# A change to a kernel

A Trainium2 kernel in Tile. Each change is traced through the code before it is run; then its result is given, and at the end why.

## The inputs

From the reference program:

~~~python
D_MODEL = 1024
BATCH = 1
SEQ = 256
DEPTH = 1
N_META = 16
GRID_W = 64
DN_HEADS = 4
DN_HEAD_DIM = 128
DN_WIDTH = DN_HEADS * DN_HEAD_DIM
DN_CHUNK = 64
CONV_W = 5
AT_Q_HEADS = 8
AT_KV_HEADS = 2
AT_HEAD_DIM = 64
AT_WIDTH = AT_Q_HEADS * AT_HEAD_DIM
AT_KV_WIDTH = AT_KV_HEADS * AT_HEAD_DIM
Q_BLOCK = 128
ROPE_THETA = 10000.0
ROPE_AXIS_DIM = AT_HEAD_DIM // 2
D_FF = 4 * D_MODEL
EPS = 1e-6
MIX_WIDTH = DN_WIDTH + AT_WIDTH
IN_SIZES = (DN_WIDTH, DN_WIDTH, DN_WIDTH, DN_WIDTH, 2 * DN_HEADS, 2 * DN_HEADS, AT_WIDTH, AT_KV_WIDTH, AT_KV_WIDTH)
IN_COLS = 4 * DN_WIDTH + 4 * DN_HEADS + AT_WIDTH + 2 * AT_KV_WIDTH
DEPTH_2 = 2
N_A_LAYERS = max(1, DEPTH_2 // 2)
N_B_LAYERS = DEPTH_2 - N_A_LAYERS
A_HEADS = D_MODEL // 128
A_HEAD_DIM = 64
A_V_DIM = 2 * A_HEAD_DIM
A_QK_WIDTH = A_HEADS * 2 * A_HEAD_DIM
A_V_WIDTH = A_HEADS * A_V_DIM
LAMBDA_INIT_BASE = 0.8
LAMBDA_INIT_AMP = 0.6
LAMBDA_INIT_RATE = 0.3
ROPE_THETA_2 = 500000.0
ROT_DIM = A_HEAD_DIM // 4
def setup_inputs(seed=0):
    out = dict(first_inputs(seed))
    for name, value in second_inputs(seed + 1).items():
        if name != "x":
            out[name + "_2"] = value
    return out
def setup_inputs(seed=0):
    import zlib
    import numpy as np
    out = dict(_drawn_inputs(seed))
    spreads = {}
    factors = {'dn_out_norm': 2.982,
     'q_norm': 8.0,
     'k_norm': 8.0,
     'norm_mix_post': 3.178,
     'norm_mlp_pre': 3.674,
     'norm_mlp_post': 3.456,
     'a_lambda_q2_2': 8.0,
     'a_lambda_k2_2': 8.0,
     'a_subln_g_2': 4.716,
     'kv_norm_g_2': 5.83,
     'mix_pre_g_2': 3.784,
     'mix_post_g_2': 3.576,
     'ffn_pre_g_2': 3.168,
     'ffn_post_g_2': 4.707,
     'a_lambda_q1_2': 64.0,
     'a_lambda_k1_2': 8.0}
    for name, (base, spread) in spreads.items():
        noise = np.random.default_rng([zlib.crc32(name.encode()), seed]).standard_normal(out[name].shape)
        drawn = base * np.exp(spread * noise) if base else spread * noise
        out[name] = __import__('jax').numpy.asarray(drawn.astype(out[name].dtype))
    for name, factor in factors.items():
        out[name] = (out[name] * factor).astype(out[name].dtype)
    return out
~~~

## The kernel

This version passes the check below. Parts that the changes do not touch are left out, as marked.

~~~python
from contextlib import ExitStack, contextmanager
import numpy as np
import concourse.bass as bass
import concourse.tile as tile
from concourse import mybir
F32 = mybir.dt.float32
F32R = mybir.dt.float32r
BF16 = mybir.dt.bfloat16
AF = mybir.ActivationFunctionType
ALU = mybir.AluOpType
AX = mybir.AxisListType
PSUM = bass.MemoryType.PSUM
NOSYNC = mybir.DependencyInfo(mybir.DependencyClass.NoSync, mybir.DependencyReason.DATA)
LNEXP, SILU = "natural_log_exp_and_others", "silu_and_others"
P = 128
NM = 16
NR = 256
NT = NM + NR
KT = 8
DH = 4
NEG = -1.0e30
EPS = 1e-6
LEVELS = (1, 2, 4, 8, 16, 32, 64)
UNIT = 1024
def _pack(c):
    off, at = {}, 0
    for k, v in c.items():
        off[k] = (at, v.shape[1])
        at += v.shape[1]
    return np.ascontiguousarray(np.concatenate([np.asarray(v) for v in c.values()], 1)), off
def _constants():
# ... lines 32 to 36 left out
    mix = {
# ... lines 38 to 40 left out
        "off": 1.0 - eye, "pick": np.tile(np.arange(7) == 3, (P, 1)) * 1.0,
# ... lines 42 to 48 left out
    rows, cols = np.divmod(np.arange(NR), 64)
# ... lines 50 to 71 left out
    return packs
def _stationary(w, rows=None, cols=None):
    w = np.asarray(w)
    if rows is not None:
        w = w[rows]
    if cols is not None:
        w = w[:, cols]
    k, m = w.shape
    t = w.reshape(k // P, P, m // P, P).transpose(1, 2, 0, 3).reshape(P, -1, UNIT)
    return np.ascontiguousarray(t.transpose(1, 0, 2))
def _moving(w):
    w = np.asarray(w)
    k, m = w.shape
    t = w.reshape(k // P, P, m // 512, 512).transpose(1, 2, 0, 3).reshape(P, -1, UNIT)
    return np.ascontiguousarray(t.transpose(1, 0, 2))
_GAINS = ["norm_mix_pre", "norm_mix_post", "norm_mlp_pre", "norm_mlp_post", "mix_pre_0", "mix_post_0",
          "ffn_pre_0", "ffn_post_0", "kv_norm", "mix_pre_1", "mix_post_1", "ffn_pre_1", "ffn_post_1"]
def _vectors(I):
# ... lines 90 to 96 left out
    c["qn"] = np.tile(I["q_norm"][0], 2)[:, None]
    c["kn"] = np.tile(I["k_norm"][0], 2)[:, None]
    c["dno"] = I["dn_out_norm"][0][:, None]
    c["sub"] = I["a_subln_g_2"][0][:, None]
    c["alog"] = np.broadcast_to(I["a_log"][0].reshape(1, 8), (P, 8))
    c["dtb"] = np.broadcast_to(I["dt_bias"][0].reshape(1, 8), (P, 8))
    for n, k in (("lq", "q"), ("lk", "k")):
        v = np.stack([I[f"a_lambda_{k}1_2"][0], I[f"a_lambda_{k}2_2"][0]], 1)
        c[n] = np.concatenate([v, np.zeros_like(v)], 0)
    return _pack(c)
def _prepare(I):
    I = {k: np.asarray(v) for k, v in I.items()}
    packs = _constants()
    packs["vecs"] = _vectors(I)
    h = np.concatenate([I["meta_tokens"], I["x"][0]], 0)
    w_in = I["w_in"][0]
    dn, at0 = np.arange(512), 2048 + 16
    pair = np.concatenate([np.concatenate([np.arange(64) + 64 * j, np.arange(64) + 64 * (4 + j)]) for j in range(4)])
    cols = np.concatenate([512 + dn, dn, 1024 + dn, at0 + 512 + np.arange(256), at0 + pair, 1536 + dn])
    qkv, kv, bq = I["a_w_qkv_2"][0], I["kv_w_2"], I["b_w_q_2"][0]
    inter = lambda n, w: np.concatenate([np.concatenate([np.arange(P) + P * j, w + np.arange(P) + P * j]) for j in range(n)])
    A = {
        "hT": np.ascontiguousarray(h.T.reshape(KT, P, NT).transpose(1, 0, 2)),
        "w_ba": np.ascontiguousarray(w_in[:, 2048:2064].reshape(KT, P, 16).transpose(1, 0, 2).reshape(P, 128)),
        "w_in": _stationary(w_in, cols=cols),
        "w_out_a": _stationary(I["w_out"][0], rows=512 + pair), "w_out_d": _stationary(I["w_out"][0], rows=dn),
        "w_up": _stationary(I["w_up"][0]), "w_down": _stationary(I["w_down"][0]),
        "w_qk": _stationary(qkv, cols=inter(KT, 1024)), "w_v": _moving(qkv[:, 2048:]),
        "w_o": _stationary(I["a_w_o_2"][0]),
        "kv_v": _moving(kv[:, 1024:]),
        "kq": _stationary(np.concatenate([kv[:, :1024], bq], 1), cols=inter(KT, 1024)),
        "b_o": _stationary(I["b_w_o_2"][0]),
    }
    for l in (0, 1):
        A[f"gu{l}"] = _stationary(I["ffn_w_gate_up_2"][l], cols=inter(22, 2816))
        A[f"fd{l}"] = _stationary(I["ffn_w_down_2"][l])
    A.update({n: p for n, (p, _) in packs.items()})
    return A, {n: o for n, (_, o) in packs.items()}
class _Feed:
    def __init__(self, b, names):
        self.b = b
        self.todo = [(n, u) for n in names for u in range(b.I[n].shape[0])]
        self.loaded, self.parts = [], None
        self.at = UNIT
        self.count = 0
    def load(self):
        b = self.b
        if self.todo:
            name, u = self.todo.pop(0)
            raw = b.wraw.tile([P, UNIT], F32, tag="raw", name="raw")
            b.nc.sync.dma_start(raw, b.I[name][u])
            self.loaded.append(raw)
    def take(self, n):
        b = self.b
        if self.at == UNIT:
            self.load()
            raw = self.loaded.pop(0)
            hi = b.wsp.tile([P, UNIT], F32R, tag="whi", name="whi")
            lo = b.wsp.tile([P, UNIT], F32R, tag="wlo", name="wlo")
            b.nc.scalar.copy(hi, raw)
            self.count += 1
            eng = b.nc.gpsimd if b.share and self.count % b.share == 0 else b.nc.vector
            eng.tensor_sub(lo, raw, hi.bitcast(F32))
            self.parts = (hi, lo)
            self.at = 0
        at = self.at
        self.at += n
        return tuple(t[:, at:at + n] for t in self.parts)
class _Net:
    def __init__(self, ctx, tc, I, off, names):
        self.tc, self.nc, self.I, self.off = tc, tc.nc, I, off
        pool = lambda n, bufs, **k: ctx.enter_context(tc.tile_pool(name=n, bufs=bufs, **k))
        self.cp = pool("cp", 1)
        self.wraw = pool("wraw", 4)
        self.wsp = pool("wsp", 3)
        self.pacc = pool("pacc", 2, space=PSUM)
        self.x = self.cp.tile([P, KT, NT], F32, name="x")
        self.share = 0
        self.tabs = {}
        self.since = []
        self.hold = None
        self.load(self.cp, "vecs")
        self.feed = _Feed(self, names)
        for j in range(0, KT, 2):
            self.nc.sync.dma_start(self.x[:, j:j + 2], I["hT"][:, j:j + 2])
            if j < 4:
                self.feed.load()
        self.load(self.cp, "c_base")
        self.table(LNEXP)
    def load(self, pool, name):
        t = pool.tile([P, self.I[name].shape[1]], F32, name=name)
        self.nc.sync.dma_start(t, self.I[name])
        for k, (a, w) in self.off[name].items():
            self.tabs[k] = t[:, a:a + w]
    def c(self, n):
        return self.tabs[n]
    def v(self, n, j=0):
        return self.tabs[n][:, j:j + 1]
    @contextmanager
    def stage(self, name, bufs, banks, alias={}):
        tc = self.tc
        with tc.tile_pool(name=name, bufs=1) as sb, tc.tile_pool(name=name + "_ps", bufs=1, space=PSUM) as ps:
            self.sb, self.ps, self.bufs, self.banks, self.alias = sb, ps, bufs, banks, alias
            yield sb
    def t(self, tag, n=NR, dt=F32):
        tag = self.alias.get(tag, tag)
        w, bufs = self.bufs[tag]
        return self.sb.tile([P, w], dt, tag=tag, name=tag, bufs=bufs)[:, :n]
    def pt(self, tag, n=512):
        return self.ps.tile([P, 512], F32, tag=tag, name=tag, bufs=self.banks[tag])[:, :n]
    def one(self, n, name):
        return self.sb.tile([P, n], F32, name=name)
    def acc(self):
        return self.pacc.tile([P, 512], F32, tag="acc", name="acc")
    def pair(self, n=NR, tag="pair"):
        t = self.t(tag, 2 * n, F32R)
        return t[:, :n], t[:, n:]
    def table(self, name):
        ins = self.nc.scalar.preload_act_table_set(name)
        for i in self.since:
            self.tc.add_manual_dep(ins.ins, i.ins.name, NOSYNC, reason="table set")
        self.since, self.loaded = [], ins
    def act(self, out, src, fn, **k):
        with self.tc.issue_after(self.loaded.ins):
            self.since.append(self.nc.scalar.activation(out, src, fn, **k))
    def mm(self, out, l, r, start=True, stop=True):
        return self.nc.tensor.matmul(out, l, r, start=start, stop=stop)
    def mm3(self, out, w, a, start, stop):
        (wh, wl), (ah, al) = w, a
        i = self.mm(out, wh, ah, start, False)
        if start and self.hold is not None:
            self.tc.add_manual_dep(i.ins, self.hold.ins.name, NOSYNC, reason="kept for later")
        self.mm(out, wh, al, False, False)
        self.mm(out, wl, ah, False, stop)
    def project(self, feed, acts, n):
        out = self.acc()[:, :n]
        for k, a in enumerate(acts):
            self.mm3(out, feed.take(P), a, k == 0, k == len(acts) - 1)
        return out
    def split(self, hi, lo, src):
        self.nc.scalar.copy(hi, src)
        self.nc.vector.tensor_sub(lo, src, hi.bitcast(F32))
    def transpose(self, out, src):
        n = src.shape[0]
        self.nc.tensor.transpose(out, src, self.c("ident")[:n, :n])
    def rsqrt(self, ss, n, d, out=None, tags=("ln", "y0", "vv")):
        V, S = self.nc.vector, self.nc.scalar
        parts = ss.shape[0]
        ln, y, v = (self.t(t, n)[:parts] for t in tags)
        r = ln if out is None else out
        self.act(ln, ss, AF.Ln, bias=self.c("eps")[:parts], scale=1.0 / d)
        S.activation(v, ss, AF.Identity, bias=self.c("eps")[:parts], scale=1.0 / d)
        self.act(y, ln, AF.Exp, scale=-0.5)
        S.activation(ln, y, AF.Square)
        V.scalar_tensor_tensor(ln, ln, -0.5, v, ALU.mult, ALU.mult)
        V.scalar_tensor_tensor(r, ln, 1.5, y, ALU.add, ALU.mult)
        return r
    def total(self, sq, n, w="ones", tag=None):
        ps = self.pt(tag or ("tot" if "tot" in self.banks else "dn"), n)
        self.mm(ps, self.c(w), sq)
        return ps
    def squares(self, ss, j, src, n):
        if j == 0:
            self.nc.scalar.activation(ss, src, AF.Square)
        else:
            sq = self.t("sq", n)
            self.nc.scalar.activation(sq, src, AF.Square)
            self.nc.vector.tensor_add(ss, ss, sq)
    def norm_in(self, gains, tok):
        nc = self.nc
        n = tok.stop - tok.start
        outs = [[self.pair(n) for _ in range(KT)] for _ in gains]
        ss = self.t("ss", n)
        for j in range(KT):
            xj = self.x[:, j, tok]
            for g, o in zip(gains, outs):
                hi, lo = o[j]
                nc.scalar.activation(hi, xj, AF.Copy, scale=self.v(g, j))
                nc.vector.scalar_tensor_tensor(lo, xj, self.v(g, j), hi.bitcast(F32), ALU.mult, ALU.subtract)
            self.squares(ss, j, xj, n)
        r = self.cp.tile([P, NT], F32, tag="r", name="r", bufs=1)[:, :n]
        self.rsqrt(self.total(ss, n), n, 1024, out=r)
        return outs, r
    def residual(self, feed, acts, gain, scale=None, part=None):
        nc = self.nc
        tok = slice(NM, NT)
        ms = [self.t("m", 2 * NR) for _ in range(KT // 2)]
        m = [ms[j // 2][:, j % 2 * NR:(j % 2 + 1) * NR] for j in range(KT)]
        ss = self.t("ss", NR)
        for j in range(KT):
            ps = self.project(feed, acts, NR)
            if part is not None:
                nc.vector.tensor_add(m[j], ps, part[j])
            elif scale is not None:
                nc.vector.tensor_mul(m[j], ps, scale)
            else:
                nc.scalar.copy(m[j], ps)
            self.squares(ss, j, m[j], NR)
        r = self.rsqrt(self.total(ss, NR), NR, 1024)
        for j in range(KT):
            t = self.t("mr")
            nc.vector.scalar_tensor_tensor(t, m[j], self.v(gain, j), r, ALU.mult, ALU.mult)
            nc.vector.tensor_add(self.x[:, j, tok], self.x[:, j, tok], t)
    NORM = {"ss": (NT, 1), "sq": (NT, 2), "ln": (NT, 2), "y0": (NT, 2), "vv": (NT, 2),
            "m": (512, 4), "mr": (NR, 2)}
    def mix(self, feed):
        bufs = dict(self.NORM, pair=(2 * NT, 8), apair=(512, 4), cs=(NT, 4), cy=(NT, 2), dn=(512, 26), sx=(512, 10), mt=(P, 6),
                    az=(NT, 3), ash=(NT, 1), aq=(NT, 2), pr=(NT, 3), pts=(3 * P, 2), mx=(1, 4), sm=(1, 4))
        del bufs["m"]
        with self.stage("mix", bufs, {"dn": 2, "sc": 1, "as": 1, "apt": 1, "apo": 1}, {"m": "dn", "prm": "pair"}) as sb:
            self.load(sb, "c_mix")
            self.share = 2
            self._mix(feed, sb)
            self.share = 0
    def _mix(self, feed, sb):
        nc = self.nc
        V, S, G = nc.vector, nc.scalar, nc.gpsimd
        tiles = ((0, NM), (NM, P), (NM + P, P))
        dn = lambda: self.t("dn", 512)
        (a,), r = self.norm_in(["norm_mix_pre"], slice(0, NT))
        areal = [(h[:, NM:], l[:, NM:]) for h, l in a]
        wba = self.one(P, "wba")
        nc.sync.dma_start(wba, self.I["w_ba"])
        wbh = sb.tile([P, P], F32R, name="wbh")
        wbl = sb.tile([P, P], F32R, name="wbl")
        self.split(wbh, wbl, wba)
        lv = {}
        for s in LEVELS:
            lv[s] = sb.tile([P, 2, P], BF16, name=f"lev{s}")
        src = [dn() for _ in range(4)]
        for q in range(4):
            w = min(512, 256 * len(LEVELS) - 512 * q)
            nc.sync.dma_start(src[q][:, :w], self.I["c_lev"][:, 512 * q:512 * q + w])
            for e in range(w // 256):
                G.tensor_copy(lv[LEVELS[2 * q + e]].rearrange("p d f -> p (d f)"), src[q][:, 256 * e:256 * (e + 1)])
        pads = []
        for q in range(2):
# ... lines 334 to 337 left out
        def conv_tile(n, cj, out):
            ps = self.project(feed, a, NT)
            pad = pads[n % 2]
            V.tensor_mul(pad[:, 2:NT + 2], ps, r)
            y = self.t("cy", NT)
            w = lambda q: self.v("conv", cj * 5 + q)
            V.tensor_scalar(y, pad[:, 0:NT], w(0), None, ALU.mult)
            for q in range(1, 5):
                V.scalar_tensor_tensor(y, pad[:, q:q + NT], w(q), y, ALU.mult, ALU.add)
            self.act(out, y, AF.Silu)
            return out
        self.table(SILU)
        kT = sb.tile([P, DH, NT], F32, name="kT")
        qT = sb.tile([P, DH, NT], F32, name="qT")
# ... lines 352 to 355 left out
        vs = [conv_tile(j, 8 + j, self.t("cs", NT)) for j in range(DH)]
# ... lines 357 to 380 left out
        self.act(e, t0, AF.Exp, scale=-1.0)
# ... lines 382 to 391 left out
        pt = psg[:, 32:56].rearrange("p (t f) -> p t f", t=3)
# ... lines 393 to 406 left out
        def norms(srcs, n, d):
            ps = self.pt("dn")[:DH, :n]
            for h in range(DH):
                self.mm(ps, self.c("pick")[:, 3 - h:7 - h], srcs[h], h == 0, h == DH - 1)
            return self.rsqrt(ps, n, d)
        def spread(rs, h, n):
            ps = self.pt("dn", n)
            self.mm(ps, self.c("ident")[:DH, h:h + 1].to_broadcast([DH, P]), rs)
            return ps
        for src, c in ((kT, 1.0), (qT, float(P) ** -0.5)):
# ... lines 417 to 426 left out
        H = [slice(h * P, (h + 1) * P) for h in range(DH)]
        def natural(src, t):
            o, n = tiles[t]
            ps = self.pt("dn")
            for h in range(DH):
                self.transpose(ps[:n, H[h]], src(h)[:, o:o + n])
            d = dn()
            S.copy(d[:n], ps[:n])
            return d
        QE, PT, LT, T, U, X, size = {}, {}, {}, {}, {}, {}, {}
        kk, qk = {}, {}
# ... lines 438 to 448 left out
            V.tensor_mul(v8(kk), v8(ps), row(self.c("off")[:n, :n], n, n, 8))
# ... lines 450 to 467 left out
                V.tensor_mul(h4(kk[t]), h4(ps), row(self.c("off"), P, P))
# ... lines 469 to 522 left out
        sx = lambda: self.t("sx", 512)
# ... lines 524 to 536 left out
        def scan(pairs, tag, last):
            R = {}
# ... lines 539 to 570 left out
        KD = {}
# ... lines 572 to 577 left out
        vn = [natural(lambda h: vs[h], t) for t in range(3)]
# ... lines 579 to 593 left out
        self.table(SILU)
        sz = []
        for j in range(DH):
            ps = self.project(feed, areal, NR)
            z = self.t("cs", NR)
            V.tensor_mul(z, ps, r[:, NM:])
            self.act(z, z, AF.Silu)
            sz.append(z)
        self.table(LNEXP)
        part = []
        for j in range(KT):
            if j % 2 == 0:
                pm = self.t("prm", 512)
            part.append(pm[:, j % 2 * NR:(j % 2 + 1) * NR])
            S.copy(part[j], self.project(feed, axial, NR))
        self.hold = None
        o4 = lambda tl, t: tl[:, :, t * P:(t + 1) * P]
        od = qT[:, :, :NR]
        sq = [dn()[:, :NR] for h in range(DH)]
        for d, t in second:
            ps = self.pt("dn")
# ... lines 615 to 618 left out
        for h in range(DH):
            S.activation(sq[h], od[:, h], AF.Square)
        rs = norms(sq, NR, P)
        delta = []
        for h in range(DH):
            V.scalar_tensor_tensor(sz[h], sz[h], self.c("dno"), od[:, h], ALU.mult, ALU.mult)
            V.tensor_mul(od[:, h], sz[h], spread(rs, h, NR))
            delta.append(self.pair(tag="dn"))
            self.split(*delta[-1], od[:, h])
        self.residual(feed, delta, "norm_mix_post", part=part)
    def axial(self, feed, a, areal, r, tiles):
        nc = self.nc
        V, S, G = nc.vector, nc.scalar, nc.gpsimd
        swap = [(p + 16) % 32 for p in range(32)]
        def heads(n, gain, tok, keep):
            acts, rr = (a, r) if n == NT else (areal, r[:, NM:])
            z = self.t("az", n)
            V.tensor_mul(z, self.project(feed, acts, n), rr)
            sq = self.t("sq", n)
            S.activation(sq, z, AF.Square)
            rs = self.rsqrt(self.total(sq, n, "bones", "as"), n, 64)
            V.scalar_tensor_tensor(z, z, self.c(gain), rs, ALU.mult, ALU.mult)
            sh = self.t("ash", n)
            V.stream_shuffle(sh, z, swap)
            V.tensor_mul(keep, z, self.c("cosa")[:, tok])
            G.tensor_mul(sh, sh, self.c("sina")[:, tok])
            V.tensor_add(keep, keep, sh)
            return keep
        ak = heads(NT, "kn", slice(0, NT), self.one(NT, "ak"))
        avz = self.t("az", NT)
        V.tensor_mul(avz, self.project(feed, a, NT), r)
        av = self.one(3 * P, "avn")
        ps = self.pt("apt")
        for t, (o, n) in enumerate(tiles):
            self.transpose(ps[:n, t * P:(t + 1) * P], avz[:, o:o + n])
        S.copy(av[:NM, 0:P], ps[:NM, 0:P])
        S.copy(av[:, P:3 * P], ps[:, P:3 * P])
        out = []
        for j in range(4):
            aq = heads(NR, "qn", slice(NM, NT), self.t("aq"))
            po = self.pt("apo")
            for kv in range(2):
                hp = slice(kv * 64, kv * 64 + 64)
                for qt in range(2):
                    o = po[hp, qt * P:(qt + 1) * P]
                    ps = self.pt("as", NT)
                    self.mm(ps, aq[hp, qt * P:(qt + 1) * P], ak[hp])
                    mx, sm = self.t("mx", 1), self.t("sm", 1)
                    V.tensor_reduce(mx, ps, AX.X, ALU.max)
                    V.tensor_scalar(mx, mx, -0.125, None, ALU.mult)
                    pr = self.t("pr", NT)
                    self.act(pr, ps, AF.Exp, bias=mx, scale=0.125, accum_out=sm)
                    V.reciprocal(sm, sm)
                    V.tensor_scalar(pr, pr, sm, None, ALU.mult)
                    pt = self.pt("apt")
                    self.transpose(pt[:, :P], pr[:, NM:NM + P])
                    self.transpose(pt[:, P:2 * P], pr[:, NM + P:])
                    self.transpose(pt[:NM, 2 * P:3 * P], pr[:, :NM])
                    sa = self.t("pts", 3 * P)
                    S.copy(sa[:, :2 * P], pt[:, :2 * P])
                    V.tensor_copy(sa[:NM, 2 * P:], pt[:NM, 2 * P:3 * P])
                    self.mm(o, av[:, P + kv * 64:P + kv * 64 + 64], sa[:, :P], True, False)
                    self.mm(o, av[:, 2 * P + kv * 64:2 * P + kv * 64 + 64], sa[:, P:2 * P], False, False)
                    self.mm(o, av[:NM, kv * 64:kv * 64 + 64], sa[:NM, 2 * P:], False, True)
            z = self.t("az")
            S.copy(z, po[:, :NR])
            out.append(self.pair(tag="apair"))
            self.split(*out[-1], z)
        return out
    def mlp(self, feed):
        nc = self.nc
        with self.stage("mlp", dict(self.NORM, pair=(512, 40), h=(NR, 2)), {"tot": 2}):
            (a,), r = self.norm_in(["norm_mlp_pre"], slice(NM, NT))
            r2 = self.one(NR, "r2")
            nc.vector.tensor_mul(r2, r, r)
            hid = []
            for j in range(32):
                ps = self.project(feed, a, NR)
                h = self.t("h")
                nc.scalar.activation(h, ps, AF.Relu)
                nc.vector.tensor_mul(h, h, h)
                hid.append(self.pair())
                self.split(*hid[-1], h)
            self.residual(feed, hid, "norm_mlp_post", r2)
    def swiglu(self, feed, l):
        nc = self.nc
        with self.stage(f"ffn{l}", dict(self.NORM, pair=(512, 30), h=(NR, 2), gt=(NR, 2)), {"tot": 2}):
            (a,), r = self.norm_in([f"ffn_pre_{l}"], slice(NM, NT))
            self.table(SILU)
            hid = []
            for j in range(22):
                pg = self.project(feed, a, NR)
                t = self.t("gt")
                nc.vector.tensor_mul(t, pg, r)
                self.act(t, t, AF.Silu)
                pu = self.project(feed, a, NR)
                h = self.t("h")
                nc.vector.tensor_mul(h, pu, t)
                hid.append(self.pair())
                self.split(*hid[-1], h)
            self.table(LNEXP)
            self.residual(feed, hid, f"ffn_post_{l}", r)
    def values(self, feed, a, r):
        nc = self.nc
        psr = self.pt("tot")
        for t in range(2):
            self.mm(psr[:, t:t + 1], r[0:1, t * P:(t + 1) * P], self.c("ones")[0:1, 0:1])
        rc = self.one(2, "rcol")
        nc.vector.tensor_copy(rc, psr[:, 0:2])
        out = [[self.t("vn", 512) for cb in range(2)] for t in range(2)]
        for cb in range(2):
            ps = [self.acc(), self.acc()]
            for k in range(KT):
                wh, wl = feed.take(512)
                for t in range(2):
                    ah, al = (p[:, t * P:(t + 1) * P] for p in a[k])
                    self.mm(ps[t], ah, wh, k == 0, False)
                    self.mm(ps[t], al, wh, False, False)
                    self.mm(ps[t], ah, wl, False, k == KT - 1)
            for t in range(2):
                nc.scalar.activation(out[t][cb], ps[t], AF.Copy, scale=rc[:, t:t + 1])
        return out
    def diff(self, feed):
        bufs = dict(self.NORM, pair=(512, 8), hp=(512, 8), vn=(512, 4), qk=(NR, 6), dsh=(NR, 2), dp=(3 * P, 6),
                    dat=(3 * P, 2), of=(NR, 2), dmx=(4, 4), dsm=(4, 4))
        with self.stage("diff", bufs, {"ds": 3, "dpt": 1, "do": 1, "tot": 1}) as sb:
            self.load(sb, "c_diff")
            self._diff(feed, sb)
    def _diff(self, feed, sb):
        nc = self.nc
        V, S, G = nc.vector, nc.scalar, nc.gpsimd
        (a,), r = self.norm_in(["mix_pre_0"], slice(NM, NT))
        idb = self.idb = self.cp.tile([P, P], BF16, name="idb")
        ngb = sb.tile([P, P], BF16, name="ngb")
        V.tensor_copy(idb, self.c("ident"))
        V.tensor_copy(ngb, self.c("negb"))
        lam, nlam, g8 = self.one(2, "lam"), self.one(1, "nlam"), self.one(1, "g8")
        V.tensor_mul(lam, self.c("lq"), self.c("lk"))
        ps = self.pt("tot", 2)
        self.mm(ps, self.c("ones"), lam)
        self.act(lam, ps, AF.Exp)
        V.tensor_sub(nlam, lam[:, 1:2], lam[:, 0:1])
        V.tensor_scalar(nlam, nlam, -0.2, None, ALU.add)
        V.tensor_scalar(g8, self.c("sub"), 0.8, None, ALU.mult)
        cr, sr = self.one(NR, "cr"), self.one(NR, "sr")
        V.tensor_mul(cr, self.c("cosd"), r)
        V.tensor_mul(sr, self.c("sind"), r)
        swap = [p ^ 8 if p < 16 else p for p in range(32)]
        def rot():
            ps = self.project(feed, a, NR)
            o, sh = self.t("qk"), self.t("dsh")
            V.tensor_mul(o, ps, cr)
            V.stream_shuffle(sh, ps, swap)
            G.tensor_mul(sh, sh, sr)
            G.tensor_add(o, o, sh)
            return o
        v = self.values(feed, a, r)
        hl = []
        for j in range(KT):
            q, k = rot(), rot()
            pt = self.pt("dpt")
            sc = [self.pt("ds") for _ in range(2)]
            mx, sm = self.t("dmx", 4), self.t("dsm", 4)
            pr = [self.t("dp", 3 * P) for _ in range(2)]
            for e in range(2):
                hp = slice(e * 64, e * 64 + 64)
                for qt in range(2):
                    o, n, i = qt * P, P * (qt + 1), 2 * qt + e
                    s = sc[e][:, o:o + n]
                    self.mm(s, q[hp, o:o + P], k[hp, :n], True, False)
                    self.mm(s[:, n - P:], idb, ngb, False, True)
                    V.tensor_reduce(mx[:, i:i + 1], s, AX.X, ALU.max)
            V.tensor_scalar(mx, mx, -0.125, None, ALU.mult)
            for e in range(2):
                for qt in range(2):
                    o, n, i = qt * P, P * (qt + 1), 2 * qt + e
                    self.act(pr[e][:, o:o + n], sc[e][:, o:o + n], AF.Exp, bias=mx[:, i:i + 1], scale=0.125,
                             accum_out=sm[:, i:i + 1])
            V.reciprocal(sm, sm)
# ... lines 798 to 810 left out
            self.mm(po[:, P:], v[1][cb][:, o:o + P], at[:, 2 * P:], False, True)
            of, sq = self.t("of"), self.t("sq")
            V.tensor_copy(of, po)
            S.activation(sq, of, AF.Square)
            rs = self.rsqrt(self.total(sq, NR), NR, P)
            V.scalar_tensor_tensor(of, of, g8, rs, ALU.mult, ALU.mult)
            hl.append(self.pair(tag="hp"))
            self.split(*hl[-1], of)
        self.residual(feed, hl, "mix_post_0")
    def stick(self, feed):
        bufs = dict(self.NORM, pair=(512, 16), hp=(512, 8), vn=(512, 4), qk=(NR, 6), zz=(3 * P, 3), sl=(3 * P, 3),
                    sp=(3 * P, 3), sat=(3 * P, 3), of=(NR, 2))
        with self.stage("stick", bufs, {"sz": 2, "sc": 2, "so": 1, "tot": 1}) as sb:
            self.load(sb, "c_stick")
            self._stick(feed, sb)
    def _stick(self, feed, sb):
        nc = self.nc
        V, S, G = nc.vector, nc.scalar, nc.gpsimd
        (ak, aq), r = self.norm_in(["kv_norm", "mix_pre_1"], slice(NM, NT))
        ngs = sb.tile([P, P], BF16, name="ngs")
        V.tensor_copy(ngs, self.c("negs"))
        v = self.values(feed, ak, r)
        hl = []
        for j in range(KT):
            k, q = self.t("qk"), self.t("qk")
            V.tensor_mul(k, self.project(feed, ak, NR), r)
            V.scalar_tensor_tensor(q, self.project(feed, aq, NR), 0.125, r, ALU.mult, ALU.mult)
            po = self.pt("so")
            for e in range(2):
                hp = slice(e * 64, e * 64 + 64)
                zt = self.pt("sz", 3 * P)
                self.mm(zt[:, :NR], k[hp, :P], q[hp])
                self.mm(zt[:, NR:], k[hp, P:], q[hp, P:])
                z, L, sp = self.t("zz", 3 * P), self.t("sl", 3 * P), self.t("sp", 3 * P)
                S.copy(z, zt)
                S.activation(L, z, AF.Abs)
                self.act(L, L, AF.Exp, scale=-1.0)
                self.act(L, L, AF.Ln, bias=self.c("one"))
                V.scalar_tensor_tensor(sp, z, 0.0, L, ALU.max, ALU.add)
                for o in (0, 2 * P):
                    G.tensor_mul(sp[:, o:o + P], sp[:, o:o + P], self.c("strict"))
                ct = self.pt("sc", 3 * P)
                self.mm(ct[:, :NR], self.c("ntrib"), sp[:, :NR], True, False)
                self.mm(ct[:, P:NR], self.c("nones"), sp[:, NR:], False, False)
                self.mm(ct[:, :P], self.idb, ngs, False, True)
                self.mm(ct[:, NR:], self.c("ntrib"), sp[:, NR:], True, False)
                self.mm(ct[:, NR:], self.idb, ngs, False, True)
                at = self.t("sat", 3 * P)
                V.tensor_add(at, z, ct)
                self.act(at, at, AF.Exp)
                cb, o = divmod((2 * j + e) * 64, 512)
                self.mm(po[hp, :NR], v[0][cb][:, o:o + 64], at[:, :NR], True, False)
                self.mm(po[hp, P:NR], v[1][cb][:, o:o + 64], at[:, NR:], False, True)
            of = self.t("of")
            V.tensor_copy(of, po[:, :NR])
            hl.append(self.pair(tag="hp"))
            self.split(*hl[-1], of)
        self.residual(feed, hl, "mix_post_1")
_ORDER = ["w_in", "w_out_a", "w_out_d", "w_up", "w_down", "w_v", "w_qk", "w_o", "gu0", "fd0", "kv_v", "kq", "b_o", "gu1", "fd1"]
def program(tc, I, out, off):
    with ExitStack() as ctx:
        b = _Net(ctx, tc, I, off, _ORDER)
        feed = b.feed
        b.mix(feed)
        b.mlp(feed)
        b.diff(feed)
        b.swiglu(feed, 0)
        b.stick(feed)
        b.swiglu(feed, 1)
        b.nc.sync.dma_start(out, b.x[:, :, NM:])
def kernel(**inputs):
    import concourse.bacc as bacc
    from concourse.bass_utils import run_bass_kernel_spmd
    arrays, off = _prepare(inputs)
    nc = bacc.Bacc("TRN2", target_bir_lowering=False, num_devices=1)
    aps = {n: nc.dram_tensor(n, a.shape, mybir.dt.from_np(a.dtype), kind="ExternalInput").ap() for n, a in arrays.items()}
    out = nc.dram_tensor("out", (P, KT, NR), F32, kind="ExternalOutput").ap()
    with tile.TileContext(nc) as tc:
        program(tc, aps, out, off)
    r = run_bass_kernel_spmd(nc, [arrays], core_ids=[0])
    return np.ascontiguousarray(r.results[0]["out"].transpose(2, 1, 0).reshape(1, NR, KT * P))
~~~

## The check

Each version is built for the chip and then run in the instruction-level simulator with its race detector on. The run must end, and the outputs must be finite and agree with the reference within bounds. A version can fail by a data race, a semaphore race, a deadlock, NaN or inf, wrong values, a read of memory that it has not written, or a refusal by the build. The simulator fills memory that was never written with NaN and refuses most reads of bytes that still belong to an earlier tile. Tile gives a tile its slot at its first write; tiles of one tag take their slots in the order in which the code first writes them, while other ready work may be reordered; a deadlock over slots is found when the kernel is built.

## Change 1, to the kernel above

~~~diff
--- before.py
+++ after.py
@@ -114,7 +114,7 @@
     pair = np.concatenate([np.concatenate([np.arange(64) + 64 * j, np.arange(64) + 64 * (4 + j)]) for j in range(4)])
     cols = np.concatenate([512 + dn, dn, 1024 + dn, at0 + 512 + np.arange(256), at0 + pair, 1536 + dn])
     qkv, kv, bq = I["a_w_qkv_2"][0], I["kv_w_2"], I["b_w_q_2"][0]
-    inter = lambda n, w: np.concatenate([np.concatenate([np.arange(P) + P * j, w + np.arange(P) + P * j]) for j in range(n)])
+    inter = lambda n, w, b=P: np.concatenate([np.concatenate([np.arange(b) + b * j, w + np.arange(b) + b * j]) for j in range(n)])
     A = {
         "hT": np.ascontiguousarray(h.T.reshape(KT, P, NT).transpose(1, 0, 2)),
         "w_ba": np.ascontiguousarray(w_in[:, 2048:2064].reshape(KT, P, 16).transpose(1, 0, 2).reshape(P, 128)),
@@ -124,7 +124,7 @@
         "w_qk": _stationary(qkv, cols=inter(KT, 1024)), "w_v": _moving(qkv[:, 2048:]),
         "w_o": _stationary(I["a_w_o_2"][0]),
         "kv_v": _moving(kv[:, 1024:]),
-        "kq": _stationary(np.concatenate([kv[:, :1024], bq], 1), cols=inter(KT, 1024)),
+        "kq": _stationary(np.concatenate([kv[:, :1024], bq], 1), cols=inter(KT // 2, 1024, 2 * P)),
         "b_o": _stationary(I["b_w_o_2"][0]),
     }
     for l in (0, 1):
@@ -135,7 +135,7 @@
 class _Feed:
     def __init__(self, b, names):
         self.b = b
-        self.todo = [(n, u) for n in names for u in range(b.I[n].shape[0])]
+        self.todo = [(n, u) for n, *cut in names for u in range(b.I[n].shape[0])[slice(*cut) if cut else slice(None)]]
         self.loaded, self.parts = [], None
         self.at = UNIT
         self.count = 0
@@ -163,8 +163,8 @@
         self.at += n
         return tuple(t[:, at:at + n] for t in self.parts)
 class _Net:
-    def __init__(self, ctx, tc, I, off, names):
-        self.tc, self.nc, self.I, self.off = tc, tc.nc, I, off
+    def __init__(self, ctx, tc, I, out, off, names):
+        self.tc, self.nc, self.I, self.out, self.off = tc, tc.nc, I, out, off
         pool = lambda n, bufs, **k: ctx.enter_context(tc.tile_pool(name=n, bufs=bufs, **k))
         self.cp = pool("cp", 1)
         self.wraw = pool("wraw", 4)
@@ -175,6 +175,7 @@
         self.tabs = {}
         self.since = []
         self.hold = None
+        self.ready, self.entry = [], None
         self.load(self.cp, "vecs")
         self.feed = _Feed(self, names)
         for j in range(0, KT, 2):
@@ -229,6 +230,8 @@
         self.mm(out, wh, al, False, False)
         self.mm(out, wl, ah, False, stop)
     def project(self, feed, acts, n):
+        if self.ready:
+            return self.ready.pop(0)
         out = self.acc()[:, :n]
         for k, a in enumerate(acts):
             self.mm3(out, feed.take(P), a, k == 0, k == len(acts) - 1)
@@ -255,55 +258,96 @@
         ps = self.pt(tag or ("tot" if "tot" in self.banks else "dn"), n)
         self.mm(ps, self.c(w), sq)
         return ps
-    def squares(self, ss, j, src, n):
+    def squares(self, ss, j, src, n, eng=None):
         if j == 0:
             self.nc.scalar.activation(ss, src, AF.Square)
         else:
             sq = self.t("sq", n)
             self.nc.scalar.activation(sq, src, AF.Square)
-            self.nc.vector.tensor_add(ss, ss, sq)
-    def norm_in(self, gains, tok):
-        nc = self.nc
+            (eng or self.nc.vector).tensor_add(ss, ss, sq)
+    def scaled(self, gain, src, n, pair):
+        hi, lo = pair
+        self.nc.scalar.activation(hi, src, AF.Copy, scale=gain)
+        self.nc.vector.scalar_tensor_tensor(lo, src, gain, hi.bitcast(F32), ALU.mult, ALU.subtract)
+        return pair
+    def inner(self, n):
+        t = self.cp.tile([P, 2 * NT], F32R, tag="a", name="a", bufs=KT)
+        return t[:, :n], t[:, n:2 * n]
+    def norm_in(self, gain, tok):
         n = tok.stop - tok.start
-        outs = [[self.pair(n) for _ in range(KT)] for _ in gains]
+        if self.entry is not None:
+            entry, self.entry = self.entry, None
+            return entry
         ss = self.t("ss", n)
+        out = []
         for j in range(KT):
             xj = self.x[:, j, tok]
-            for g, o in zip(gains, outs):
-                hi, lo = o[j]
-                nc.scalar.activation(hi, xj, AF.Copy, scale=self.v(g, j))
-                nc.vector.scalar_tensor_tensor(lo, xj, self.v(g, j), hi.bitcast(F32), ALU.mult, ALU.subtract)
+            out.append(self.scaled(self.v(gain, j), xj, n, self.inner(n)))
             self.squares(ss, j, xj, n)
         r = self.cp.tile([P, NT], F32, tag="r", name="r", bufs=1)[:, :n]
-        self.rsqrt(self.total(ss, n), n, 1024, out=r)
-        return outs, r
-    def residual(self, feed, acts, gain, scale=None, part=None):
+        return out, self.rsqrt(self.total(ss, n), n, 1024, out=r)
+    def residual(self, feed, acts, gain, scale=None, part=None, nxt=None, bank="lin"):
         nc = self.nc
+        V = nc.vector
         tok = slice(NM, NT)
+        nxt = nxt if len(feed.todo) + len(feed.loaded) > len(acts) else None
         ms = [self.t("m", 2 * NR) for _ in range(KT // 2)]
         m = [ms[j // 2][:, j % 2 * NR:(j % 2 + 1) * NR] for j in range(KT)]
         ss = self.t("ss", NR)
+        lin = []
+        if nxt:
+            gg = self.cp.tile([P, KT], F32, tag="gg", name="gg", bufs=1)
+            V.tensor_mul(gg, self.c(gain), self.c(nxt))
+            for j in range(KT):
+                lin.append([self.t("lin", 2 * NR, F32R) for _ in range(2)])
+                self.scaled(self.v(nxt, j), self.x[:, j, tok], NR, [t[:, :NR] for t in lin[j]])
         for j in range(KT):
             ps = self.project(feed, acts, NR)
             if part is not None:
-                nc.vector.tensor_add(m[j], ps, part[j])
+                V.tensor_add(m[j], ps, part[j])
             elif scale is not None:
-                nc.vector.tensor_mul(m[j], ps, scale)
+                V.tensor_mul(m[j], ps, scale)
             else:
                 nc.scalar.copy(m[j], ps)
             self.squares(ss, j, m[j], NR)
+            if nxt:
+                self.scaled(gg[:, j:j + 1], m[j], NR, [t[:, NR:] for t in lin[j]])
+        both = []
+        if nxt:
+            both = [self.pt(bank, 2 * NR) for _ in range(2)]
+            w = [[feed.take(P) for _ in range(KT)] for _ in range(2)]
+            for k0, k1 in ((0, KT - 1), (KT - 1, KT)):
+                for i in range(2):
+                    for k in range(k0, k1):
+                        self.mm3(both[i], w[i][k], lin[k], k == 0, k == KT - 1)
         r = self.rsqrt(self.total(ss, NR), NR, 1024)
+        ss = self.t("ss", NR)
+        pairs = []
         for j in range(KT):
-            t = self.t("mr")
-            nc.vector.scalar_tensor_tensor(t, m[j], self.v(gain, j), r, ALU.mult, ALU.mult)
-            nc.vector.tensor_add(self.x[:, j, tok], self.x[:, j, tok], t)
+            t, xj = self.t("mr"), self.x[:, j, tok]
+            V.scalar_tensor_tensor(t, m[j], self.v(gain, j), r, ALU.mult, ALU.mult)
+            V.tensor_add(xj, xj, t)
+            if nxt:
+                pairs.append(self.scaled(self.v(nxt, j), xj, NR, self.inner(NR)))
+                self.squares(ss, j, xj, NR, nc.gpsimd)
+            else:
+                nc.sync.dma_start(self.out[:, j], xj)
+        if nxt:
+            for ps in both:
+                t = self.cp.tile([P, NR], F32, tag="ready", name="ready", bufs=2)
+                V.tensor_mul(t, ps[:, NR:], r)
+                V.tensor_add(t, t, ps[:, :NR])
+                self.ready.append(t)
+            rn = self.cp.tile([P, NT], F32, tag="r", name="r", bufs=1)[:, :NR]
+            self.entry = pairs, self.rsqrt(self.total(ss, NR), NR, 1024, out=rn)
     NORM = {"ss": (NT, 1), "sq": (NT, 2), "ln": (NT, 2), "y0": (NT, 2), "vv": (NT, 2),
-            "m": (512, 4), "mr": (NR, 2)}
+            "m": (512, 4), "mr": (NR, 2), "lin": (512, 16)}
     def mix(self, feed):
-        bufs = dict(self.NORM, pair=(2 * NT, 8), apair=(512, 4), cs=(NT, 4), cy=(NT, 2), dn=(512, 26), sx=(512, 10), mt=(P, 6),
+        bufs = dict(self.NORM, apair=(512, 4), cs=(NT, 4), cy=(NT, 2), dn=(512, 26), sx=(512, 10), mt=(P, 6),
                     az=(NT, 3), ash=(NT, 1), aq=(NT, 2), pr=(NT, 3), pts=(3 * P, 2), mx=(1, 4), sm=(1, 4))
-        del bufs["m"]
-        with self.stage("mix", bufs, {"dn": 2, "sc": 1, "as": 1, "apt": 1, "apo": 1}, {"m": "dn", "prm": "pair"}) as sb:
+        for n in ("m", "lin", "mr"):
+            del bufs[n]
+        with self.stage("mix", bufs, {"dn": 2, "sc": 1, "as": 1, "apt": 1, "apo": 1}, {"m": "dn", "lin": "dn", "mr": "cy"}) as sb:
             self.load(sb, "c_mix")
             self.share = 2
             self._mix(feed, sb)
@@ -313,7 +357,7 @@
         V, S, G = nc.vector, nc.scalar, nc.gpsimd
         tiles = ((0, NM), (NM, P), (NM + P, P))
         dn = lambda: self.t("dn", 512)
-        (a,), r = self.norm_in(["norm_mix_pre"], slice(0, NT))
+        a, r = self.norm_in("norm_mix_pre", slice(0, NT))
         areal = [(h[:, NM:], l[:, NM:]) for h, l in a]
         wba = self.one(P, "wba")
         nc.sync.dma_start(wba, self.I["w_ba"])
@@ -603,7 +647,7 @@
         part = []
         for j in range(KT):
             if j % 2 == 0:
-                pm = self.t("prm", 512)
+                pm = self.cp.tile([P, 2 * NT], F32, tag="a", name="part", bufs=KT)
             part.append(pm[:, j % 2 * NR:(j % 2 + 1) * NR])
             S.copy(part[j], self.project(feed, axial, NR))
         self.hold = None
@@ -625,7 +669,7 @@
             V.tensor_mul(od[:, h], sz[h], spread(rs, h, NR))
             delta.append(self.pair(tag="dn"))
             self.split(*delta[-1], od[:, h])
-        self.residual(feed, delta, "norm_mix_post", part=part)
+        self.residual(feed, delta, "norm_mix_post", part=part, nxt="norm_mlp_pre", bank="dn")
     def axial(self, feed, a, areal, r, tiles):
         nc = self.nc
         V, S, G = nc.vector, nc.scalar, nc.gpsimd
@@ -687,8 +731,8 @@
         return out
     def mlp(self, feed):
         nc = self.nc
-        with self.stage("mlp", dict(self.NORM, pair=(512, 40), h=(NR, 2)), {"tot": 2}):
-            (a,), r = self.norm_in(["norm_mlp_pre"], slice(NM, NT))
+        with self.stage("mlp", dict(self.NORM, pair=(512, 32), h=(NR, 2)), {"tot": 2, "lin": 2}):
+            a, r = self.norm_in("norm_mlp_pre", slice(NM, NT))
             r2 = self.one(NR, "r2")
             nc.vector.tensor_mul(r2, r, r)
             hid = []
@@ -699,11 +743,11 @@
                 nc.vector.tensor_mul(h, h, h)
                 hid.append(self.pair())
                 self.split(*hid[-1], h)
-            self.residual(feed, hid, "norm_mlp_post", r2)
+            self.residual(feed, hid, "norm_mlp_post", r2, nxt="mix_pre_0")
     def swiglu(self, feed, l):
         nc = self.nc
-        with self.stage(f"ffn{l}", dict(self.NORM, pair=(512, 30), h=(NR, 2), gt=(NR, 2)), {"tot": 2}):
-            (a,), r = self.norm_in([f"ffn_pre_{l}"], slice(NM, NT))
+        with self.stage(f"ffn{l}", dict(self.NORM, pair=(512, 22), h=(NR, 2), gt=(NR, 2)), {"tot": 2, "lin": 2}):
+            a, r = self.norm_in(f"ffn_pre_{l}", slice(NM, NT))
             self.table(SILU)
             hid = []
             for j in range(22):
@@ -717,7 +761,7 @@
                 hid.append(self.pair())
                 self.split(*hid[-1], h)
             self.table(LNEXP)
-            self.residual(feed, hid, f"ffn_post_{l}", r)
+            self.residual(feed, hid, f"ffn_post_{l}", r, nxt=("kv_norm", None)[l])
     def values(self, feed, a, r):
         nc = self.nc
         psr = self.pt("tot")
@@ -739,7 +783,7 @@
                 nc.scalar.activation(out[t][cb], ps[t], AF.Copy, scale=rc[:, t:t + 1])
         return out
     def diff(self, feed):
-        bufs = dict(self.NORM, pair=(512, 8), hp=(512, 8), vn=(512, 4), qk=(NR, 6), dsh=(NR, 2), dp=(3 * P, 6),
+        bufs = dict(self.NORM, hp=(512, 8), vn=(512, 4), qk=(NR, 6), dsh=(NR, 2), dp=(3 * P, 6),
                     dat=(3 * P, 2), of=(NR, 2), dmx=(4, 4), dsm=(4, 4))
         with self.stage("diff", bufs, {"ds": 3, "dpt": 1, "do": 1, "tot": 1}) as sb:
             self.load(sb, "c_diff")
@@ -747,7 +791,7 @@
     def _diff(self, feed, sb):
         nc = self.nc
         V, S, G = nc.vector, nc.scalar, nc.gpsimd
-        (a,), r = self.norm_in(["mix_pre_0"], slice(NM, NT))
+        a, r = self.norm_in("mix_pre_0", slice(NM, NT))
         idb = self.idb = self.cp.tile([P, P], BF16, name="idb")
         ngb = sb.tile([P, P], BF16, name="ngb")
         V.tensor_copy(idb, self.c("ident"))
@@ -772,10 +816,11 @@
             G.tensor_mul(sh, sh, sr)
             G.tensor_add(o, o, sh)
             return o
-        v = self.values(feed, a, r)
         hl = []
         for j in range(KT):
             q, k = rot(), rot()
+            if j == 0:
+                v = self.values(feed, a, r)
             pt = self.pt("dpt")
             sc = [self.pt("ds") for _ in range(2)]
             mx, sm = self.t("dmx", 4), self.t("dsm", 4)
@@ -816,9 +861,9 @@
             V.scalar_tensor_tensor(of, of, g8, rs, ALU.mult, ALU.mult)
             hl.append(self.pair(tag="hp"))
             self.split(*hl[-1], of)
-        self.residual(feed, hl, "mix_post_0")
+        self.residual(feed, hl, "mix_post_0", nxt="ffn_pre_0", bank="ds")
     def stick(self, feed):
-        bufs = dict(self.NORM, pair=(512, 16), hp=(512, 8), vn=(512, 4), qk=(NR, 6), zz=(3 * P, 3), sl=(3 * P, 3),
+        bufs = dict(self.NORM, pair=(512, 8), hp=(512, 8), vn=(512, 4), qk=(NR, 6), zz=(3 * P, 3), sl=(3 * P, 3),
                     sp=(3 * P, 3), sat=(3 * P, 3), of=(NR, 2))
         with self.stage("stick", bufs, {"sz": 2, "sc": 2, "so": 1, "tot": 1}) as sb:
             self.load(sb, "c_stick")
@@ -826,15 +871,21 @@
     def _stick(self, feed, sb):
         nc = self.nc
         V, S, G = nc.vector, nc.scalar, nc.gpsimd
-        (ak, aq), r = self.norm_in(["kv_norm", "mix_pre_1"], slice(NM, NT))
+        ak, r = self.norm_in("kv_norm", slice(NM, NT))
+        aq = [self.scaled(self.v("mix_pre_1", j), self.x[:, j, NM:], NR, self.pair()) for j in range(KT)]
         ngs = sb.tile([P, P], BF16, name="ngs")
         V.tensor_copy(ngs, self.c("negs"))
-        v = self.values(feed, ak, r)
-        hl = []
+        hl, ks, qs = [], [], []
         for j in range(KT):
-            k, q = self.t("qk"), self.t("qk")
-            V.tensor_mul(k, self.project(feed, ak, NR), r)
-            V.scalar_tensor_tensor(q, self.project(feed, aq, NR), 0.125, r, ALU.mult, ALU.mult)
+            if j % 2 == 0:
+                for _ in range(2):
+                    ks.append(self.t("qk"))
+                    V.tensor_mul(ks[-1], self.project(feed, ak, NR), r)
+                if j == 0:
+                    v = self.values(feed, ak, r)
+            qs.append(self.t("qk"))
+            V.scalar_tensor_tensor(qs[j], self.project(feed, aq, NR), 0.125, r, ALU.mult, ALU.mult)
+            k, q = ks[j], qs[j]
             po = self.pt("so")
             for e in range(2):
                 hp = slice(e * 64, e * 64 + 64)
@@ -865,11 +916,12 @@
             V.tensor_copy(of, po[:, :NR])
             hl.append(self.pair(tag="hp"))
             self.split(*hl[-1], of)
-        self.residual(feed, hl, "mix_post_1")
-_ORDER = ["w_in", "w_out_a", "w_out_d", "w_up", "w_down", "w_v", "w_qk", "w_o", "gu0", "fd0", "kv_v", "kq", "b_o", "gu1", "fd1"]
+        self.residual(feed, hl, "mix_post_1", nxt="ffn_pre_1", bank="sz")
+_ORDER = [("w_in",), ("w_out_a",), ("w_out_d",), ("w_up",), ("w_down",), ("w_qk", 0, 2), ("w_v",), ("w_qk", 2, None), ("w_o",),
+          ("gu0",), ("fd0",), ("kq", 0, 2), ("kv_v",), ("kq", 2, None), ("b_o",), ("gu1",), ("fd1",)]
 def program(tc, I, out, off):
     with ExitStack() as ctx:
-        b = _Net(ctx, tc, I, off, _ORDER)
+        b = _Net(ctx, tc, I, out, off, _ORDER)
         feed = b.feed
         b.mix(feed)
         b.mlp(feed)
@@ -877,7 +929,6 @@
         b.swiglu(feed, 0)
         b.stick(feed)
         b.swiglu(feed, 1)
-        b.nc.sync.dma_start(out, b.x[:, :, NM:])
 def kernel(**inputs):
     import concourse.bacc as bacc
     from concourse.bass_utils import run_bass_kernel_spmd
~~~

### Trace

1. The diff, hunk by hunk.
- `inter` gains a block width `b`. `kq` is packed as 256 k-columns, then 256 q-columns, four times.
- `_Feed.todo` accepts a cut per weight name. `_Net` takes `out` and adds `ready` and `entry`.
- `project` pops `ready` first. `squares` takes an engine. `scaled` and `inner` are new; `inner` uses `cp` tag `a`, 8 slots of [P, 544].
- `norm_in` takes one gain and may return `entry`.
- `residual` adds `gg`, 16 `lin` tiles, two PSUM tiles `both` of tag `bank`, two `ready` tiles, the next norm's `rn`, and per-j output DMAs.
- `NORM` adds `lin`. `mix` drops `pair`, and aliases `m` and `lin` to `dn` and `mr` to `cy`. `part` moves to tag `a`.
- `mlp`, `swiglu` and `stick` resize `pair`, `diff` drops it, and `mlp` and `swiglu` add PSUM tag `lin`. `values` moves behind the first two projections.
- `_ORDER` is cut to match, and the final DMA is removed.

2. Weight order. Does each consumer get its own columns? One unit is 1024 columns, or eight `take(P)`. `w_in` has 2816 columns, so 22 units; `w_out_a` and `w_out_d` take 4 each; every later residual takes `len(acts)` units. `feed.at` is therefore UNIT when `both` starts. The 16 takes for `w` consume two units: up-blocks 0 and 1 for mlp, q0 and k0 for diff, gate 0 and up 0 for swiglu, and k0 and k1 for stick. `("w_qk", 0, 2), ("w_v",), ("w_qk", 2, None)` matches `if j == 0: v = self.values(...)`. In stick the order is k0, k1, values, q0, q1, k2, k3, which matches `j % 2 == 0`; the last trip j=7 takes only q7. The order agrees.

3. Held weights. `w` keeps slices of two `whi` and two `wlo` tiles, and those tags have 3 slots each. No third unit is needed before the matmuls of `both`, so this cannot block.

4. Algebra. The updated x is `x + gain*m*r`. The left half of `both` is W applied to `nxt*x`, and the right half is W applied to `nxt*gain*m`. The `ready` tile is right half times r plus left half, with r varying per token along the free dimension. That equals the projection of the updated, unnormalised activations. Consumers still apply their own r, or r2 in mlp. Each `lin[k]` has halves 0:256 and 256:512, so one matmul writes 512 fp32 values, exactly a 2 KiB bank. The Trainium skill's PSUM page allows that size. The values hold.

5. Slots of tag `a` in mix. Tiles 0 to 7 are the first norm. The four `part` tiles take the slots of a0 to a3 after the `areal` projections. The eight new inner tiles take the slots of a4 to a7, then those of `part`, whose last read is `V.tensor_add(m[j], ps, part[j])`, placed before them. Each `part` tile is 544 wide and 512 columns are used. No slot cycle arises here.

6. SBUF tag `dn` in mix has 26 slots. Inside `residual`, delta holds 4, `lin` 16 and `m` 4, which makes 24. The four `sq` tiles finish at `norms`. The 16 `lin` tiles are first written before `m`, and their first writes wait for no later `dn` tile. This fits.

7. The other rotating tiles. `ss` has one slot; its second use starts after `total` reads the first. `ln` has two slots: r occupies one to the end, and the second rsqrt uses the other and writes to `rn`. The cp tile `r` is replaced only after the last use of the old one, including `scale=r` in swiglu. These close.

8. PSUM in mix's residual. The call is `self.residual(feed, delta, "norm_mix_post", part=part, nxt="norm_mlp_pre", bank="dn")`. The guard compares remaining units with `len(acts)`=4. Four units of `w_out_d` plus all of mlp and later remain, so `nxt` stays set. Then `both = [self.pt(bank, 2 * NR) for _ in range(2)]` takes two tiles of PSUM tag `dn`. The stage declares `{"dn": 2, "sc": 1, "as": 1, "apt": 1, "apo": 1}`, so `dn` has exactly two slots. The matmuls write both[0] and both[1], filling both.

9. Which bank does the next line use? `r = self.rsqrt(self.total(ss, NR), NR, 1024)` calls `self.pt(tag or ("tot" if "tot" in self.banks else "dn"), n)`. No tag is passed, and mix's banks have no `tot`, so this is a third `dn` tile. The alias dictionary affects `t` only; `pt` does not consult it.

10. Could the third tile be written before `both`? Its first write is the matmul in `total`, later in the code than the first writes of both[0] and both[1]. Tiles of one tag are first written in code order, so it must take a slot one of them gives back.

11. When do they give it back? Their last readers are `V.tensor_mul(t, ps[:, NR:], r)` and `V.tensor_add(t, t, ps[:, :NR])`. The first needs r, which comes from the rsqrt that reads the third tile. The chain is: `total` waits for a `dn` slot, the slot waits for `tensor_mul`, `tensor_mul` waits for r, and r waits for `total`. No other instruction can free either bank. Earlier `dn` users, such as `spread`, do not add a slot. The cycle is present on every schedule.

12. The same question elsewhere. mlp and swiglu declare `{"tot": 2, "lin": 2}`, diff uses `ds` (3 slots) with a separate `tot`, and stick uses `sz` (2 slots) with `tot`. In these four, `total` has its own bank and no cycle forms.

13. Banks in number. `pacc` has 2. mix adds 6, mlp 4, diff 6 and stick 6, so the total is at most 8.

14. SBUF space in stick, as the largest visible sum. NORM is 52800 bytes, and `pair`, `hp`, `vn`, `qk`, four 3-slot tags and `of` are 16384+16384+8192+6144+18432+2048, giving 120384. The persistent part, `gg` apart, is x 8704, `r` 1088, `idb` 256, `a` 34816, `ready` 2048, `wraw` 16384 and `wsp` 24576, or 87872. That makes 208256 against about 212992. The constant packs come on top, roughly 4 KB by the names in use, but `_constants` and `_vectors` are partly left out, so the total cannot be formed. This stays a possible refusal, not a shown one.

15. Engines and operands. `nc.gpsimd` in `squares` adds `ss` and `sq`, both SBUF, so the ban on GpSimd in PSUM is respected. `ready` tiles are in SBUF, and every consumer of `project` accepts SBUF. The output DMA per j reads `xj` after its add, and in swiglu 1 all eight are issued, covering the whole output.

16. Weighing. The space margin in stick is tight but unproven. The `dn` cycle in mix is certain and is met in the first stage. The forecast is that the build finds a deadlock over the PSUM slots of `dn`.

Verdict before the run: it deadlocks (chance of passing: 4 in 100).

### Result

The version deadlocked.

~~~text
DeadlockException: Deadlock detected!
Tile gg_6561 (needed by I-6562, InstTensorTensor from kernel.py::300) is waiting for a slot of tag 'gg' (without tag= or offset=, a tile's tag is its name) of pool 'cp' (bufs=1); all of that tag's slots are held by gg_4179.
Tile dn_2942 (needed by I-2943, InstMatmult from kernel.py::224) is waiting for a slot of tag 'dn' (without tag= or offset=, a tile's tag is its name) of pool 'mix_ps' (bufs=2); all of that tag's slots are held by dn_2880, dn_2881.
Tile whi_3178 (needed by I-3180, InstTensorCopy from kernel.py::156) is waiting for a slot of tag 'whi' (without tag= or offset=, a tile's tag is its name) of pool 'wsp' (bufs=3); all of that tag's slots are held by whi_3067, whi_3104, whi_3141.
Tile raw_3250 (needed by I-3251, InstDMACopy from kernel.py::147) is waiting for a slot of tag 'raw' (without tag= or offset=, a tile's tag is its name) of pool 'wraw' (bufs=4); all of that tag's slots are held by raw_3102, raw_3139, raw_3176, raw_3213.
If the tiles on a line above must be live at the same time, raise bufs= for their tag or give some of them another tag.
  line 939, in kernel: with tile.TileContext(nc) as tc:
~~~

## Trying a fix

Steps 8 to 11 found this fault: dn_2942 is the tile of `total`, and dn_2880 and dn_2881 are `both`. The waits on gg, whi and raw follow from it. The repair must give `total` a bank outside `dn`; mix already fills eight, so it reuses `as`.

~~~diff
--- before.py
+++ after.py
@@ -256,5 +256,5 @@
         return r
     def total(self, sq, n, w="ones", tag=None):
-        ps = self.pt(tag or ("tot" if "tot" in self.banks else "dn"), n)
+        ps = self.pt(tag or ("tot" if "tot" in self.banks else "as"), n)
         self.mm(ps, self.c(w), sq)
         return ps
~~~

In mix's residual `total` can now write `as` while `both` fills `dn`, so r frees both banks. The attention tiles of `as` end before this. Mix still declares 6 banks beside `pacc`. Space looks safe: 8 slots of `a` take 17408 bytes, not the 34816 of step 14, so stick sums to 190848 before packs. What remains is a left-out use of `total` or `as`, or a fault in a later stage that the deadlock hid. Chance of passing: 86 in 100.

The patched version passed the check.

The run confirms that the cycle over `dn` is gone and that the slots and the space hold in all stages; the patched version was not run on a chip. The patch cures the fault. `both` keeps its two banks and the change stays whole. The "must" in the text before the patch was too strong: writing the line `r = self.rsqrt(self.total(ss, NR), NR, 1024)` before the matmuls of `both` would also break this cycle by the slot rule, since `total` would then have its `dn` slot first and give it back without waiting for `both`; that version was not run. All fallback sums in mix now share the one slot of `as`, the first norm's included, instead of the two of `dn`. No other printed place needs mending.

## Why change 1 failed

The deciding rule comes from the message and the stated slot rule: a tile waits for a free slot of its tag, and tiles of one tag are first written in code order. In the kernel before the change, `residual` held no `dn` bank across `total`, and each sum's tile was given back after its own `rsqrt` had read it.

On a chip. The build stops while the instructions are being ordered, so no program exists and nothing reaches a chip.

The trace in hindsight. The forecast was right, and steps 8 to 11 decided it. Step 14 is false at "`a` 34816": eight slots of [P, 544] in fp32 are 8 × 544 × 4 = 17408 bytes. The persistent part as listed is then 70464, not 87872, and the sum 190848, not 208256, about 22 KB below 212992 before the constant packs. "The space margin in stick is tight" in step 16 falls with it. Step 14 is also false in calling stick "the largest visible sum": in mix the rotating tiles, without the small `mx` and `sm`, come to 114176 bytes and `kT` and `qT` add 8704, which makes 122880 against 120384 for stick. The pack size in step 14 rested on lines left out, and was a guess. The patched version builds and passes, which settles space, the weight order of step 2 and the algebra of step 4. No second fault showed.

To carry over. When a change holds PSUM tiles of a tag across a helper call, resolve the tag that the helper picks in that stage, fallback included, and check that a slot remains for it if the held tiles' last readers need the helper's result.
